# A change to a kernel

A Trainium2 kernel in raw Bass. Each change is traced through the code before it is run; then its result is given, and at the end why.

## The inputs

From the reference program:

~~~python
D_MODEL = 1024
BATCH = 1
SEQ = 512
DEPTH = 1
CTX_LEN = 256
GRID_W = 64
D_MIX = D_MODEL
D_ATTN = D_MIX // 2
D_CONV = D_MIX - D_ATTN
HEAD_DIM = 64
N_Q_HEADS = D_ATTN // HEAD_DIM
N_KV_HEADS = 2
GROUP = N_Q_HEADS // N_KV_HEADS
ROPE_AXIS_DIM = HEAD_DIM // 2
ROPE_THETA = 10000.0
Q_BLOCK = 128
CONV_WIDTH = 31
CONV_PAD = (CONV_WIDTH - 1) // 2
EPS = 1e-6
Q_LO, Q_HI = 0, D_ATTN
K_LO, K_HI = Q_HI, Q_HI + N_KV_HEADS * HEAD_DIM
V_LO, V_HI = K_HI, K_HI + N_KV_HEADS * HEAD_DIM
ZA_LO, ZA_HI = V_HI, V_HI + D_ATTN
GLU_LO, GLU_HI = ZA_HI, ZA_HI + 2 * D_CONV
ZC_LO, ZC_HI = GLU_HI, GLU_HI + D_CONV
D_IN = ZC_HI
DEPTH_2 = 2
BLOCK_Q = 128
LN_EPS = 1e-5
N_SB_HEADS = D_MODEL // (2 * HEAD_DIM)
N_DSA_HEADS = D_MODEL // (2 * HEAD_DIM)
N_IDX_HEADS = 4
IDX_DIM = 64
DSA_TOPK_MAX = 256
N_DIFF_HEADS = D_MODEL // (2 * HEAD_DIM)
DIFF_DIM = HEAD_DIM
D_FF = ((-(-8 * D_MODEL // 3)) + 255) // 256 * 256
SB_W = N_SB_HEADS * HEAD_DIM
DSA_W = N_DSA_HEADS * HEAD_DIM
def setup_inputs(seed=0):
    out = dict(first_inputs(seed))
    for name, value in second_inputs(seed + 1).items():
        if name != "x":
            out[name + "_2"] = value
    return out
def setup_inputs(seed=0):
    import zlib
    import numpy as np
    out = dict(_drawn_inputs(seed))
    spreads = {}
    factors = {'ctx': 3.462,
     'b_mod': 3.222,
     'norm_w': 3.027,
     'q_norm_w': 8.0,
     'k_norm_w': 8.0,
     'conv_b': 7.337,
     'conv_ln_w': 4.039,
     'conv_ln_b': 8.0,
     'b_pw': 6.151,
     'b_mod_2': 3.605,
     'lam_q1_2': 5.914,
     'lam_k1_2': 4.616,
     'lam_q2_2': 4.326,
     'lam_k2_2': 8.0,
     'subln_g_2': 23.225}
    for name, (base, spread) in spreads.items():
        noise = np.random.default_rng([zlib.crc32(name.encode()), seed]).standard_normal(out[name].shape)
        drawn = base * np.exp(spread * noise) if base else spread * noise
        out[name] = jnp.asarray(drawn.astype(out[name].dtype))
    for name, factor in factors.items():
        out[name] = (out[name] * factor).astype(out[name].dtype)
    return out
~~~

## The kernel

This version passes the check below. Parts that the changes do not touch are left out, as marked.

~~~python
from contextlib import ExitStack
import numpy as np
import concourse.bass as bass
from concourse import mybir
ALU = mybir.AluOpType
ACT = mybir.ActivationFunctionType
AX = mybir.AxisListType
F32 = mybir.dt.float32
F32R = mybir.dt.float32r
BF16 = mybir.dt.bfloat16
I32 = mybir.dt.int32
P = 128
SEQ, CTX, D = 512, 256, 1024
TT, CT, KT = SEQ // P, CTX // P, D // P
HD = 64
NH, NKV = 8, 2
# ... lines 17 to 50 left out
ZOFF = (0, 512, 1024, 896)
# ... lines 52 to 78 left out
ROWS = (3, 0, 2, 1)
# ... lines 80 to 89 left out
def program(nc, t, out):
    ctx = ExitStack()
    with ctx:
        def sb(name, shape, dt=F32):
            return ctx.enter_context(nc.sbuf_tensor(name, shape, dt))
        def sem(name):
            return ctx.enter_context(nc.semaphore(name))
        xT = sb("xT", [P, KT, SEQ])
        with ExitStack() as o:
            sqd, spd = [o.enter_context(nc.sbuf_tensor(n, [P, KT, SEQ], F32)) for n in ("sqd", "spd")]
        uH = sb("uH", [P, KT, SEQ], F32R)
        uL = sb("uL", [P, KT, SEQ], F32R)
# ... lines 102 to 112 left out
        tmp = sb("tmp", [P, 2, SEQ])
# ... lines 114 to 128 left out
        wT4 = [[w[:, s, 0:4 * WCOL].rearrange("p (k n) -> p k n", k=4) for s in range(2)] for w in (wraw, whi, wlo)]
        wide = [[w[:, s, :].rearrange("p (k n) -> p k n", k=4) for s in range(2)] for w in (wraw, whi, wlo)]
        pair = [acc[:, 2 * p:2 * p + 2, :].rearrange("p a n -> p (a n)") for p in range(2)]
        fmx, fsum, finv = small[:, 216:224], small[:, 224:232], small[:, 232:240]
        oTp = [X[:, 0, :], X[:, 1, :], X[:, 2, :], modp[:, :]]
        scS = small[:, 0:8]
        scC = small[:, 8:16]
        ssq = small[:, 16:22]
        rstd = small[:, 22:28]
        qss = small[:, 32:76]
        qrs = small[:, 76:120]
        nmx = small[:, 120:152]
        rsum = small[:, 152:184]
        rinv = small[:, 184:216]
        ones1 = small[:, 242:243]
        eps1, eps2 = small[:, 240:241], small[:, 241:242]
        vec_in, x_in, ctx_in, tab_in, out_sem = sem("vec_in"), sem("x_in"), sem("ctx_in"), sem("tab_in"), sem("out_sem")
        w_landed = [sem("w_landed0"), sem("w_landed1")]
        m_landed = [sem("m_landed0"), sem("m_landed1")]
        m_first = [sem(f"m_first{i}") for i in range(4)]
        hi_done, lo_done, chunk_done = sem("hi_done"), sem("lo_done"), sem("chunk_done")
        acc_read = [sem("acc_read0"), sem("acc_read1")]
        consts, vecT, cols_rd, cpad_rd = sem("consts"), sem("vecT"), sem("cols_rd"), sem("cpad_rd")
        tick_done, mrow_rd, msum_rd, modT, mod_rd = sem("tick_done"), sem("mrow_rd"), sem("msum_rd"), sem("modT"), sem("mod_rd")
        ssq_rd, rin_rd, rstd_rd, xn_rd, sc_rd = sem("ssq_rd"), sem("rin_rd"), sem("rstd_rd"), sem("xn_rd"), sem("sc_rd")
        xjob, x_read = sem("xjob"), sem("x_read")
        u_tmp, u_hi, u_lo = sem("u_tmp"), sem("u_hi"), sem("u_lo")
        ctx_read, sq_rd, qv_rd, qrs_rd, rope_rd = sem("ctx_read"), sem("sq_rd"), sem("qv_rd"), sem("qrs_rd"), sem("rope_rd")
        qkT, qk_hi, qk_lo, kz_rd = sem("qkT"), sem("qk_hi"), sem("qk_lo"), sem("kz_rd")
        s_rd, mx_rd, p_rd, t_rd, pt_rd, pv_rd, o_rd = [sem(n) for n in ("s_rd", "mx_rd", "p_rd", "t_rd", "pt_rd", "pv_rd", "o_rd")]
        conv_rd, cmean, cd_rd, csq_rd, cvar, crs, ct_rd = [sem(n) for n in (
            "conv_rd", "cmean", "cd_rd", "csq_rd", "cvar", "crs", "ct_rd")]
        oT = sem("oT")
        ax_rd, ang_rd, sin_rd, odd_in = sem("ax_rd"), sem("ang_rd"), sem("sin_rd"), sem("odd_in")
# ... lines 163 to 170 stand in the diff
        ln_mean, ln_d, ln_sq, ln_var, ln_rs, ln_t = [sem(n) for n in (
            "ln_mean", "ln_d", "ln_sq", "ln_var", "ln_rs", "ln_t")]
        ln_pre, ln_m4, ln_sh, ln_pair, ln_six, ln_row, ln_v, ln_far, half_done = [sem(n) for n in (
            "ln_pre", "ln_m4", "ln_sh", "ln_pair", "ln_six", "ln_row", "ln_v", "ln_far", "half_done")]
        h_hi, h_lo = sem("h_hi"), sem("h_lo")
        lam_rd, fs_rd, fmx_rd, fp_rd, fa_rd, ft_rd, fpv_rd, fo_rd, fo_half = [sem(n) for n in (
            "lam_rd", "fs_rd", "fmx_rd", "fp_rd", "fa_rd", "ft_rd", "fpv_rd", "fo_rd", "fo_half")]
        odd_tile, odd_vrp, ob_rd, osq_rd, osum_rd, fac_rd, fo_last = [sem(n) for n in (
            "odd_tile", "odd_vrp", "ob_rd", "osq_rd", "osum_rd", "fac_rd", "fo_last")]
        dq_rd, dinv_rd, fp2_rd, wsc_rd, kn_rd = sem("dq_rd"), sem("dinv_rd"), sem("fp2_rd"), sem("wsc_rd"), sem("kn_rd")
        fpt_rd = [sem("fpt_rd0"), sem("fpt_rd1")]
        sln_sq, sln_v, sln_rs = sem("sln_sq"), sem("sln_v"), sem("sln_rs")
        fin_T, fin_v, fin_a = sem("fin_T"), sem("fin_v"), sem("fin_a")
        vch, ach, gch = sem("vector_chain"), sem("scalar_chain"), sem("gpsimd_chain")
        b1 = ExitStack()
        def s1(name, shape, dt=F32):
            return b1.enter_context(nc.sbuf_tensor(name, shape, dt))
        def overlay(specs):
            with ExitStack() as o:
                return [o.enter_context(nc.sbuf_tensor(name, shape, dt)) for name, shape, dt in specs]
        xtok, ctok, xn = overlay([("xtok", [P, TT, D], F32), ("ctok", [P, CT, D], F32), ("xn", [P, TT, D], F32)])
        sq, = overlay([("pad_sq", [P, 8192], F32), ("sq", [P, 2816], F32)])[1:]
        sqt, sqk = sq[:, 0:2048], sq[:, 2048:2816]
        kdup, = overlay([("pad_kd", [P, 8192 + 1536], F32), ("kdup", [P, 6, 2, 2, HD], F32)])[1:]
        sgt, = overlay([("pad_sg", [P, 8192], F32), ("sgt", [P, 2, SEQ], F32)])[1:]
        sz = s1("sz", [P, 8, SEQ])
        qH = s1("qH", [P, 4, SEQ], F32R)
        qL = s1("qL", [P, 4, SEQ], F32R)
        ptb = s1("ptb", [P, 2, 768])
        ptT = s1("ptT", [P, 2, 768])
        mfirst, = overlay([("mfirst", [P, 4, 2, GW], F32)])
        gt, = overlay([("gt", [P, 4, 256], F32)])
        ucH = s1("ucH", [P, KT, CTX], F32R)
        ucL = s1("ucL", [P, KT, CTX], F32R)
        flatH, flatL = (w[:, :, :].rearrange("p k n -> p (k n)") for w in (ucH, ucL))
        kH, kL = (w[:, :, :].rearrange("p k n -> p (k n)")[:, 0:3072].rearrange("p (e g n) -> p e g n", e=2, g=2)
                  for w in (uH, uL))
        yH, yL = (w.rearrange("p (k n) -> p k n", k=4) for w in (flatH, flatL))
        utp = s1("utp", [P, 4, SEQ + 2 * PAD])
        vr1, cwr = overlay([("vr1", [P, 3, P], F32), ("cwr", [P, 512], F32)])
        cy = s1("cy", [P, 4, SEQ])
        qtok = s1("qtok", [P, TT, 512])
        kvt = s1("kvt", [P, 6, 256])
        b1.close()
        e2 = ExitStack()
        def s2(name, shape, dt=F32):
            return e2.enter_context(nc.sbuf_tensor(name, shape, dt))
        T0 = s2("T0", [P, TT, EVEN])
        kid = s2("kid", [P, TT, 2, HD])
        kdd = s2("kdd", [P, TT, 2, HD])
        score = s2("score", [P, 3, SEQ])
        work = s2("work", [P, 3, SEQ])
        ptd = s2("ptd", [P, 2, SEQ])
        ge, = overlay([("ge", [P, 4, 256], F32)])
        ptdT = s2("ptdT", [P, 2, SEQ])
        Mk = s2("Mk", [P, 3, SEQ], BF16)
        wsc = s2("wsc", [P, TT, 4])
        smask = s2("smask", [P, P], BF16)
        negtri = s2("negtri", [P, P])
        negone = s2("negone", [P, P])
        m8 = s2("m8", [P, 3, 8])
        cnt = s2("cnt", [P, 3, 2])
# ... lines 233 to 240 stand in the diff
        hH, hL = overlay([("hH", [P, 22, SEQ], F32R), ("hL", [P, 22, SEQ], F32R)])
        o2 = ExitStack()
        def s3(name, shape, dt=F32):
            return o2.enter_context(nc.sbuf_tensor(name, shape, dt))
        T1 = s3("T1", [P, TT, 3 * D])
        pdf = s3("pdf", [P, 2, 2, SEQ])
        pdT = s3("pdT", [P, 2, SEQ])
        qkH = s3("qkH", [P, 2, 2, SEQ], F32R)
        qkL = s3("qkL", [P, 2, 2, SEQ], F32R)
        got = s3("got", [P, 4, 256])
        outb = s3("outb", [P, 2, 512])
        osq = s3("osq", [P, 512])
        subg = s3("subg", [P, P])
        lv = s3("lv", [P, 4, HD])
        o2.close()
        w_in, w_out, w_pw = t["w_in"][0], t["w_out"][0], t["w_pw"][0]
        k_lo, v_hi, za, glu, zc = 512, 768, 768, 1280, 2304
        def cut(w, c0, n=WCOL):
            return w[:, c0:c0 + n].rearrange("(k p) n -> p k n", p=P)
        sources = []
        for j in range(2):
            sources += [cut(w_in, glu + 512 + WCOL * j), cut(w_in, glu + WCOL * j)]
        sources += [cut(w_in, WCOL * j) for j in range(2)] + [cut(w_in, k_lo)]
        sources += [cut(w_in, za + WCOL * j) for j in range(2)] + [cut(w_in, zc + WCOL * j) for j in range(2)]
        sources += [cut(w_pw, WCOL * j) for j in range(2)]
        sources += [cut(w_out, WCOL * j) for j in range(4)]
        even, odd = t["w_in_even_2"][0], t["w_in_odd_2"][0]
        sources += [cut(even, WCOL * j, min(WCOL, EVEN - WCOL * j)) for j in EORD]
        sources += [cut(t["w_out_even_2"][0], WCOL * j) for j in range(4)]
        N_UP = {0: len(sources), 1: len(sources) + 34 + 16}
        N_DN = {l: N_UP[l] + 22 for l in range(2)}
        N_ODD = N_DN[0] + 12
        A_DN = {0: N_DN[0], 1: N_DN[1] - 8}
# ... lines 274 to 338 left out
        def _(sp):
            def load_chunk(n):
# ... lines 341 to 343 left out
                if N_ODD <= n < N_ODD + 12:
                    w = 512 // len(src)
                    for c, part in src:
                        sp.dma_start(wide[0][n % 2][:, :, w * c:w * c + w], part).then_inc(w_landed[n % 2], 16)
# ... lines 348 to 436 left out
        def _(pool):
# ... lines 438 to 462 left out
            for tt in range(TT):
                link(g.tensor_tensor(qv[:, tt], qv[:, tt],
                                     qrs[:, tt * NH:tt * NH + NH].unsqueeze(2).to_broadcast([P, NH, HD]), ALU.mult))
                link(g.tensor_tensor(qv[:, tt], qv[:, tt],
                                     qkw[:, 0:1, :].to_broadcast([P, NH, HD]), ALU.mult))
            pool.wait_ge(kn_rd, 1)
            for tt in range(TT):
                for heads, src, dsts in ((2, kvt[:, 2 + tt, 0:P], [0, 1]), (NH, qtok[:, tt], None)):
# ... lines 471 to 480 left out
                    if dsts is None:
                        link(g.tensor_tensor(one, tm[0], tm[1], ALU.subtract))
                        link(g.tensor_tensor(two, tm[2], tm[3], ALU.add))
                    else:
                        for e in dsts:
                            d = kdup[:, 2 + tt, :, e, :].rearrange("p h (a z f) -> p h a z f", a=2, z=2)
                            link(g.tensor_tensor(d[:, :, :, 0, :], tm[0], tm[1], ALU.subtract))
# ... lines 488 to 500 left out
            def turn_heads(src, heads, tm_, tt, out2=None, sem_=None, count=0):
# ... lines 502 to 509 left out
                for o1, o2_ in ([(one, two)] if out2 is None else [(out2[:, e, 0:32].unsqueeze(1), out2[:, e, 32:64].unsqueeze(1)) for e in range(2)]):
                    link(g.tensor_tensor(o1, tm[0], tm[1], ALU.subtract))
# ... lines 512 to 549 left out
            link(g.memset(negtri[:], -1.0))
            g.affine_select(out=negtri[:], in_=negtri[:], compare_op=ALU.is_ge, fill=0.0, base=0,
                            pattern=[[-1, P]], channel_multiplier=1)
            g.memset(negone[:], -1.0)
            link(g.memset(smask[:], 0.0))
            g.affine_select(out=smask[:], in_=smask[:], compare_op=ALU.is_gt, fill=BIG, base=0,
                            pattern=[[1, P]], channel_multiplier=-1).then_inc(rp_rd, 1)
            pool.wait_ge(rp_rd, 1)
# ... lines 558 to 568 left out
            for tt in range(TT):
                turn_heads(T0[:, tt, DSQ:DSK], NH, ge, tt, sem_=dq_rd)
# ... lines 571 to 573 left out
            def far_half(L, a):
# ... lines 575 to 590 left out
                for x in range(4, 8):
                    g.tensor_tensor(xT[:, x], xT[:, x], spare(L, 1), ALU.subtract).then_inc(ln_far, 1)
# ... lines 593 to 599 left out
            def turn_pair(r):
                odd_out(pool, PAIR_PIECE[r], range(4))
                for tt in range(TT):
# ... lines 603 to 612 left out
                    link(g.tensor_tensor(one, tm[0], tm[1], ALU.subtract))
# ... lines 614 to 632 left out
            for h in range(3, NH - 1):
# ... lines 634 to 637 left out
        def _(pe):
# ... lines 639 to 730 left out
            def by_token(o, n, nt, xh, xl, ncol=WCOL, turn=None, u0=None):
# ... lines 732 to 734 left out
                for i, (tt, k) in enumerate(steps):
# ... lines 736 to 742 left out
                    mm(oo, xh[:, k, xs], h, start=(k == 0 and (u0 is None or tt % 2 == 0)), stop=False,
                       skip_group_check=u0 is not None)
                    mm(oo, xh[:, k, xs], l, start=False, stop=False, skip_group_check=u0 is not None)
                    last = mm(oo, xl[:, k, xs], h, start=False, stop=(k == KT - 1), skip_group_check=u0 is not None)
# ... lines 747 to 814 left out
            NS = 4 * NH
# ... lines 816 to 829 left out
            pe.wait_ge(o_rd, NH)
# ... lines 831 to 848 left out
            for e in range(10):
# ... lines 850 to 855 left out
                if e == 4:
                    pe.wait_ge(rp_rd, 1)
# ... lines 858 to 861 left out
                            last = tr(X[:, j, tt * P:tt * P + P], src, ident[:])
                        last.then_inc(ixT, 1)
                if e == 5:
                    pe.wait_ge(ix_lo, 3)
                    for i in range(12):
                        q, h = i // 4 + 1, i % 4
                        if i >= 3:
                            pe.wait_ge(ixr_rd, i - 2)
                        o, w = X[:, i % 3, 0:(q + 1) * P], slice(0, (q + 1) * P)
                        q_h, q_l = ixH[:, h // 2, q * P:q * P + P], ixL[:, h // 2, q * P:q * P + P]
                        mm(o, q_h, izH[:, h % 2, w], start=True, stop=False)
                        mm(o, q_h, izL[:, h % 2, w], start=False, stop=False)
                        mm(o, q_l, izH[:, h % 2, w], start=False, stop=True).then_inc(ixs_rd, 1)
            def sb_job(j):
                c0 = (SBQ, SBK)[j % 2] + (j // 2) * P
                if j >= 2:
                    pe.wait_ge(job_lo, j)
                for tt in range(TT):
                    last = tr(ps[:, 6 if j == 1 else 7, tt * P:tt * P + P], T0[:, tt, c0:c0 + P], ident[:])
                last.then_inc(jobT, 1)
            def region(h):
                return ps[:, 3 * (h % 2):3 * (h % 2) + 3, :].rearrange("p b n -> p (b n)")
            def sb_scores(h):
                z, sl, e = region(h), 4 * ((h // 2) % 2), h % 2
                pe.wait_ge(job_lo, 2 * (h // 2) + 2)
                if h >= 2:
                    pe.wait_ge(wgt_rd, h - 1)
                for kt in range(4):
                    w = SEQ - kt * P
                    o = z[:, ZOFF[kt]:ZOFF[kt] + w]
                    ks, qs = slice(kt * P, kt * P + P), slice(kt * P, SEQ)
                    mm(o, uH[:, sl + 1 + e, ks], uH[:, sl, qs], start=(kt != 3), stop=False, skip_group_check=True)
                    mm(o, uH[:, sl + 1 + e, ks], uL[:, sl, qs], start=False, stop=False, skip_group_check=True)
                    mm(o, uL[:, sl + 1 + e, ks], uH[:, sl, qs], start=False, stop=False, skip_group_check=True)
# ... lines 896 to 909 stand in the diff
                if h >= 1:
                    pe.wait_ge(so_rd, h)
                for q in range(TT):
                    for kt in range(q + 1):
                        o0 = ZOFF[kt] + (q - kt) * P
                        last = mm(ps[:, 6, q * HD:q * HD + HD], spt[:, h % 2, o0:o0 + P],
                                  T0[:, kt, SBV + h * HD:SBV + h * HD + HD], start=(kt == 0), stop=(kt == q))
                last.then_inc(sv_rd, 1)
            def dsa_job(j):
                pe.wait_ge(job_lo, j)
                if j == 9:
                    pe.wait_ge(dq_rd, TT)
                for tt in range(TT):
                    src = kdd[:, tt].rearrange("p e d -> p (e d)") if j == 8 else \
                        T0[:, tt, DSQ + (j - 9) * P:DSQ + (j - 9) * P + P]
                    last = tr(ps[:, 7 if j < 10 else 3, tt * P:tt * P + P], src, ident[:])
                last.then_inc(jobT, 1)
            acc_gone(pe, NC1 + 9)
            acc_gone(pe, NC1 + 8)
            pe.wait_ge(mod_rd, TURNS[9] + 1)
            sb_job(0)
            sb_job(1)
            pe.wait_ge(zero_rd, 8)
            sb_scores(0)
            sb_scores(1)
            sb_job(2)
            for h in range(NH):
                sb_suffix(h)
                if h % 2 == 0 and h + 3 < NH:
                    sb_job(h + 3)
                if h >= 1:
                    sb_values(h - 1)
                if h + 2 < NH:
                    sb_scores(h + 2)
                if h % 2 == 1 and h + 3 < NH:
# ... lines 945 to 978 left out
            pe.wait_ge(wgt_rd, NH - 1)
# ... lines 980 to 982 left out
            sb_values(NH - 1)
            pe.wait_ge(so_rd, NH)
# ... lines 985 to 1024 left out
            pe.wait_ge(do_rd, NH)
# ... lines 1026 to 1028 left out
            def feed_forward(l):
                n0, a0 = N_UP[l], use_of(N_UP[l])
                with pe.Fori(0, 11) as i:
                    for e in range(2):
# ... lines 1033 to 1036 left out
                        for s_ in range(2 * KT):
                            if s_ == KT and e == 0 and l == 0:
# ... lines 1039 to 1041 left out
                            k, m = (s_ // 2, s_ % 2) if e == 0 else (s_ % KT, s_ // KT)
# ... lines 1043 to 1063 left out
            def odd_half(n):
# ... lines 1065 to 1070 left out
                for s_ in range(16):
                    tt, k = (s_ % 4, s_ // 4) if p == 0 else (s_ // 4, s_ % 4)
# ... lines 1073 to 1082 left out
                    if s_ == 15:
# ... lines 1084 to 1096 left out
            def diff_scores(i):
                h, q = i // 4, ROWS[i % 4]
# ... lines 1099 to 1119 left out
            def diff_turn(i):
# ... lines 1121 to 1126 left out
                for c in range(ROWS[i % 4] + 1):
                    last = tr(ps[:, p_bank(i), c * P:c * P + P], pdf[:, i % 2, 0, c * P:c * P + P], ident[:])
                last.then_inc(ft_rd, 1)
            def diff_values(i):
                h, q = i // 4, ROWS[i % 4]
# ... lines 1132 to 1182 left out
        def _(act):
# ... lines 1184 to 1190 left out
            A(cols[:], X[:, 0, 0:NCOL], ACT.Copy).then_inc(cols_rd, 1)
# ... lines 1192 to 1196 left out
            def split_high(n):
# ... lines 1198 to 1200 left out
                A(whi[:, n % 2, :], wraw[:, n % 2, :], ACT.Copy).then_inc(hi_done, 1)
            def copy_group(g):
# ... lines 1203 to 1207 left out
                A(mrow[:], sums_bank(g)[:, 0:P], ACT.Copy).then_inc(mrow_rd, 1)
            def high(i, dst):
                act.wait_ge(u_tmp, i + 1)
                A(dst, tmp[:, i % 2, 0:dst.shape[-1]], ACT.Copy).then_inc(u_hi, 1)
# ... lines 1212 to 1223 left out
            for tt in range(6):
                src = xtok[:, tt] if tt < 4 else ctok[:, tt - 4]
                A(xn[:, tt] if tt < 4 else ctok[:, tt - 4], src, ACT.Copy, scale=rstd[:, tt:tt + 1]).then_inc(xn_rd, 1)
# ... lines 1227 to 1233 left out
            for n in range(N_PW):
# ... lines 1235 to 1239 left out
                elif N_Q <= n < N_KV:
                    c0 = WCOL * (n - N_Q)
                    A(qtok[:, 0:2, c0:c0 + WCOL], pair[n % 2][:, 0:512].rearrange("p (t n) -> p t n", t=2),
                      ACT.Copy).then_inc(acc_read[n % 2], 1)
                elif n == N_KV:
                    A(kvt[:, 2:4, :], pair[n % 2][:, 0:512].rearrange("p (t n) -> p t n", t=2),
                      ACT.Copy).then_inc(acc_read[n % 2], 1)
                    A(kvt[:, 0:2, :], X[:, 0, :].rearrange("p (t n) -> p t n", t=2), ACT.Copy).then_inc(ctx_read, 1)
# ... lines 1248 to 1267 left out
            for j in range(6):
                act.wait_ge(qkT, j + 1)
                if j < 4:
                    A(qH[:, j], X[:, j % 2, :], ACT.Copy).then_inc(qk_hi, 1)
                else:
                    src = key_banks(j)
                    A(kH[0:HD, 0, j - 4], src[0:HD], ACT.Copy)
                    A(kH[HD:P, 1, j - 4], src[HD:P], ACT.Copy).then_inc(qk_hi, 1)
            NS = 4 * NH
# ... lines 1277 to 1282 left out
            def move(i):
# ... lines 1284 to 1286 left out
                A(ptT[:, i % 2, :], X[:, 0:2, :].rearrange("p a n -> p (a n)")[:, 0:768], ACT.Copy).then_inc(pt_rd, 1)
# ... lines 1288 to 1301 left out
            A(utp[:, 0, 0:SEQ], acc[:, 1, :], ACT.Ln, scale=2.0, bias=eps1).then_inc(crs, 1)
            act.wait_ge(crs, 1)
            A(utp[:, 0, 0:SEQ], utp[:, 0, 0:SEQ], ACT.Exp, scale=-0.5).then_inc(crs, 1)
# ... lines 1305 to 1326 left out
            for i in range(8):
                high(U_B2 + i, uH[:, i])
                A(xT[:, i], xT[:, i], ACT.Copy, scale=ALPHA).then_inc(ax_rd, 1)
            for e in range(10):
# ... lines 1331 to 1334 left out
                A(T0[:, 0:2, c0:c0 + w], pair[n % 2][:, 0:512].rearrange("p (t n) -> p t n", t=2)[:, :, 0:w],
                  ACT.Copy).then_inc(acc_read[n % 2], 1)
                if e < 9:
                    split_high(n + 2)
                if e == 4:
                    for j in range(3):
                        act.wait_ge(ixT, j + 1)
                        if j < 2:
                            A(ixH[:, j], X[:, j, :], ACT.Copy, scale=0.125).then_inc(ix_hi, 1)
                        else:
                            A(izH[0:HD, 0], X[0:HD, j, :], ACT.Copy)
                            A(izH[HD:P, 1], X[HD:P, j, :], ACT.Copy).then_inc(ix_hi, 1)
                if e == 5:
                    for i in range(12):
                        w = (i // 4 + 2) * P
                        act.wait_ge(ixs_rd, i + 1)
                        if i >= 2:
                            act.wait_ge(ix_acc, i - 1)
                        A(ixr[:, i % 2, 0:w], X[:, i % 3, 0:w], ACT.Relu).then_inc(ixr_rd, 1)
            def job_high(j, sl, bank, keys):
                act.wait_ge(jobT, j + 1)
                if keys:
                    A(uH[0:HD, sl + 1], ps[0:HD, bank, :], ACT.Copy)
                    A(uH[HD:P, sl + 2], ps[HD:P, bank, :], ACT.Copy).then_inc(job_hi, 1)
                else:
                    A(uH[:, sl], ps[:, bank, :], ACT.Copy, scale=0.125).then_inc(job_hi, 1)
            def sb_high(j):
                p = j // 2
                if j == 0:
                    act.wait_ge(chunk_done, NC1 + 10)
                if p >= 2:
                    act.wait_ge(z_rd, 2 * p - 2)
                job_high(j, 4 * (p % 2), 6 if j == 1 else 7, j % 2 == 1)
            nc.scalar.preload_act_table_set(LOG_EXP)
            def sb_softplus(h):
                w = zw[:, h % 2]
                act.wait_ge(zmin_rd, h + 1)
                A(w, w, ACT.Exp).then_inc(zexp_rd, 1)
                act.wait_ge(zexp_rd, h + 1)
                A(w, w, ACT.Ln, bias=1.0).then_inc(zln_rd, 1)
            def region(h):
# ... lines 1376 to 1390 stand in the diff
                    sb_high(h + 3)
                if h in (5, 6):
                    act.wait_ge(z_rd, h + 1)
                    job_high(h + 3, 0, 7, h == 5)
            def dsa_high(p):
                if p >= 2:
                    act.wait_ge(ds_rd, 8 * p - 8)
                job_high(9 + p, 4 * (p % 2), 3, False)
            def dsa_exps(i):
                w = (i % 4 + 1) * P
                act.wait_ge(dmx_rd, i + 1)
                if i >= 2:
                    act.wait_ge(dt_rd, i - 1)
                A(ptd[:, i % 2, 0:w], ps[:, i % 3, 0:w], ACT.Exp, bias=nmx[:, i:i + 1],
                  accum_out=rsum[:, i:i + 1]).then_inc(dp_rd, 1)
            def dsa_move(i):
                w = (i % 4 + 1) * P
                act.wait_ge(dt_rd, i + 1)
                if i >= 2:
                    act.wait_ge(dpv_rd, i - 1)
                A(ptdT[:, i % 2, 0:w], ps[:, 4 + i % 2, 0:w], ACT.Copy).then_inc(dpt_rd[i % 2], 1)
            dsa_exps(0)
            dsa_exps(1)
            for i in range(NS):
                if i % 2:
                    dsa_move(i)
                if i % 8 == 2 and i // 8 + 1 < 4:
                    dsa_high(i // 8 + 1)
                if i + 2 < NS:
                    dsa_exps(i + 2)
            def mixer_high(l, ks=range(KT)):
                for k in ks:
                    act.wait_ge(aoT, 8 * l + k + 1)
                    A(uH[:, k], X[:, k % 3, :], ACT.Copy).then_inc(ao_hi, 1)
# ... lines 1425 to 1431 left out
            def mean_row(L):
                act.wait_ge(ln_mean, L + 1)
                A(spare(L, 1), X[:, 0, :], ACT.Copy).then_inc(ln_row, 1)
# ... lines 1435 to 1466 left out
            def feed_forward(l):
                n0, a0 = N_UP[l], use_of(N_UP[l])
                with act.Fori(0, 11) as i:
# ... lines 1470 to 1474 left out
                    A(whi[:, p, :], wraw[:, p, :], ACT.Copy).then_inc(hi_done, 1)
# ... lines 1476 to 1478 left out
                    A(whi[:, p, :], wraw[:, p, :], ACT.Copy).then_inc(hi_done, 1)
                    act.wait_ge(acc_read[(a0 + 1) % 2], 2 * i + acc_count(a0 + 1))
                    A(hH[:, :, :].rearrange("p k n -> p (k n)")[:, bass.ds(i * 1024, 1024)],
                      tmp[:, :, :].rearrange("p k n -> p (k n)"), ACT.Copy).then_inc(h_hi, 1)
# ... lines 1483 to 1498 left out
            def odd_tile_out(p, tt):
# ... lines 1500 to 1510 left out
                A(T1[:, tt, c0:c0 + 512], acc[:, tt, :], ACT.Copy).then_inc(acc_read[0], 1)
# ... lines 1512 to 1514 left out
            def diff_high(h, e, bank):
# ... lines 1516 to 1518 left out
                A(qkH[:, h % 2, e], ps[:, bank, :], ACT.Copy, scale=1.0 if e else 0.125).then_inc(job_hi, 1)
            def diff_exps(i):
                w = (ROWS[i % 4] + 1) * P
# ... lines 1522 to 1524 left out
                for c in range(2):
                    A(pdf[:, i % 2, c, 0:w], ps[:, s_bank(i) + c, 0:w], ACT.Exp, bias=fmx[:, 2 * (i % 4) + c:2 * (i % 4) + c + 1],
                      accum_out=rsum[:, i - i % 4 + ROWS[i % 4]:i - i % 4 + ROWS[i % 4] + 1] if c == 0 else fsum[:, i % 4:i % 4 + 1]).then_inc(fp2_rd if c == 0 else fp_rd, 1)
            def diff_move(i):
                w = (ROWS[i % 4] + 1) * P
# ... lines 1530 to 1532 left out
                A(pdT[:, i % 2, 0:w], ps[:, p_bank(i), 0:w], ACT.Copy).then_inc(fpt_rd[i % 2], 1)
            def diff_copy(h):
# ... lines 1535 to 1537 left out
                A(outb[:, h % 2, :], ps[:, 7, :], ACT.Copy).then_inc(ob_rd, 1)
# ... lines 1539 to 1584 left out
            diff_copy(NH - 1)
            diff_square(NH - 1)
            mixer_high(1, range(3))
            mixer_high(1, range(3, 5))
            diff_root(NH - 1)
# ... lines 1590 to 1594 left out
            for tt in range(2, TT):
                act.wait_ge(fin_T, 4 + tt + 1)
                A(otok[:, tt, 512:D], ps[:, 2 * tt + 1, :], ACT.Copy).then_inc(fin_a, 1)
        @block.vector
        def _(dve):
# ... lines 1600 to 1605 left out
            def split_low(n):
                dve.wait_ge(hi_done, n + 1)
                V.tensor_tensor(wlo[:, n % 2, :], wraw[:, n % 2, :], whi[:, n % 2, :].bitcast(F32),
                                ALU.subtract).then_inc(lo_done, 1)
# ... lines 1610 to 1619 left out
            def low(i, dst, hi):
                dve.wait_ge(u_hi, i + 1)
                V.tensor_tensor(dst, tmp[:, i % 2, 0:dst.shape[-1]], hi.bitcast(F32), ALU.subtract).then_inc(u_lo, 1)
# ... lines 1623 to 1639 left out
            def modulate(i):
                f, c, w = i + 8, i // 8, SEQ if i < 8 else CTX
# ... lines 1642 to 1652 left out
            def tap(q):
                j, k = q // TAPS, q % TAPS
                w = cols[:, VCW + q:VCW + q + 1]
                if k == 0:
                    link(V.tensor_scalar(cy[:, j], utp[:, j, 0:SEQ], w, cols[:, VCB + j:VCB + j + 1], ALU.mult, ALU.add))
                elif k < TAPS - 1:
                    link(V.scalar_tensor_tensor(cy[:, j], utp[:, j, k:k + SEQ], w, cy[:, j], ALU.mult, ALU.add))
                else:
                    V.scalar_tensor_tensor(cy[:, j], utp[:, j, k:k + SEQ], w, cy[:, j], ALU.mult, ALU.add)\
                        .then_inc(conv_rd, 1)
            TG = 12
            for n in range(N_PW):
                if n in (2, 4):
                    group_columns(3 + n // 2)
                if n in (1, 3):
# ... lines 1668 to 1670 left out
                    V.tensor_tensor(utp[:, 2 * j:2 * j + 2, PAD:PAD + SEQ], acc[:, 2 * (n % 2):2 * (n % 2) + 2, :],
# ... lines 1672 to 1714 left out
            for j in range(6):
                dve.wait_ge(qk_hi, j + 1)
                if j < 4:
                    V.tensor_tensor(qL[:, j], X[:, j % 2, :], qH[:, j].bitcast(F32), ALU.subtract).then_inc(qk_lo, 1)
                else:
                    src = key_banks(j)
                    V.tensor_tensor(kL[0:HD, 0, j - 4], src[0:HD], kH[0:HD, 0, j - 4].bitcast(F32), ALU.subtract)
                    V.tensor_tensor(kL[HD:P, 1, j - 4], src[HD:P], kH[HD:P, 1, j - 4].bitcast(F32),
                                    ALU.subtract).then_inc(qk_lo, 1)
            NS = 4 * NH
# ... lines 1725 to 1746 left out
            head_out(NH - 1)
# ... lines 1748 to 1750 left out
            vr = utp[:, 0, 0:SEQ]
# ... lines 1752 to 1816 left out
            def sum_group(g_):
                dve.wait_ge(modT, g_)
                for kt in range(KT):
                    k = 4 * g_ + kt // 2
                    dve.wait_ge(m_landed[k % 2], 16 * ((k - 16) // 2 + 1))
                    w, c = mraw[:, k % 2, kt % 2, :], cpad[:, kt, 2:3]
                    if kt == 0:
                        V.tensor_scalar(msum[:], w, c, None, ALU.mult).then_inc(msum_rd, 1)
                    else:
                        dve.wait_ge(msum_rd, msum_at(g_) + kt)
                        V.scalar_tensor_tensor(msum[:], w, c, msum[:], ALU.mult, ALU.add).then_inc(msum_rd, 1)
            def topk(r_):
                q, k = r_ // 16, r_ % 16
                w = (q + 2) * P
                src = score if k == 0 else work
                link(V.max(m8[:, q], src[:, q, 0:w]))
                if k < 15:
                    link(V.match_replace(work[:, q, 0:w], m8[:, q], src[:, q, 0:w], LOWEST))
                else:
                    select(q)
# ... lines 1837 to 1846 left out
            for e in range(10):
# ... lines 1848 to 1862 left out
                if e == 4:
                    for j in range(3):
                        dve.wait_ge(ix_hi, j + 1)
                        if j < 2:
                            V.scalar_tensor_tensor(ixL[:, j], X[:, j, :], 0.125, ixH[:, j].bitcast(F32),
                                                   ALU.mult, ALU.subtract).then_inc(ix_lo, 1)
                        else:
                            V.tensor_tensor(izL[0:HD, 0], X[0:HD, j, :], izH[0:HD, 0].bitcast(F32), ALU.subtract)
                            V.tensor_tensor(izL[HD:P, 1], X[HD:P, j, :], izH[HD:P, 1].bitcast(F32),
                                            ALU.subtract).then_inc(ix_lo, 1)
                if e == 5:
                    dve.wait_ge(wsc_rd, 1)
                    for i in range(12):
                        q, h = i // 4, i % 4
                        w = (q + 2) * P
                        dve.wait_ge(ixr_rd, i + 1)
                        if i:
                            dve.wait_ge(ix_acc, i)
                        sc_, wc = score[:, q, 0:w], wsc[:, q + 1, h:h + 1]
                        if h == 0:
                            V.tensor_scalar(sc_, ixr[:, i % 2, 0:w], wc, None, ALU.mult).then_inc(ix_acc, 1)
                        else:
                            V.scalar_tensor_tensor(sc_, ixr[:, i % 2, 0:w], wc, sc_, ALU.mult, ALU.add).then_inc(ix_acc, 1)
                    dve.wait_ge(ix_acc, 12)
                    for q in range(3):
                        d = score[:, q, (q + 1) * P:(q + 2) * P]
                        link(V.tensor_tensor(d, d, cmask[:], ALU.add))
                if 6 <= e < 9:
                    for r_ in range(*((0, 8), (8, 14), (14, 18))[e - 6]):
                        topk(r_)
            def job_low(j, sl, bank, keys):
                dve.wait_ge(job_hi, j + 1)
                if keys:
                    V.tensor_tensor(uL[0:HD, sl + 1], ps[0:HD, bank, :], uH[0:HD, sl + 1].bitcast(F32), ALU.subtract)
                    V.tensor_tensor(uL[HD:P, sl + 2], ps[HD:P, bank, :], uH[HD:P, sl + 2].bitcast(F32),
                                    ALU.subtract).then_inc(job_lo, 1)
                else:
                    V.scalar_tensor_tensor(uL[:, sl], ps[:, bank, :], 0.125, uH[:, sl].bitcast(F32),
                                           ALU.mult, ALU.subtract).then_inc(job_lo, 1)
            def sb_low(j):
                job_low(j, 4 * (j // 2 % 2), 6 if j == 1 else 7, j % 2 == 1)
            def region(h):
                return ps[:, 3 * (h % 2):3 * (h % 2) + 3, :].rearrange("p b n -> p (b n)")[:, 0:1280]
# ... lines 1906 to 1918 stand in the diff
                    .then_inc(so_rd, 1)
            sb_low(0)
            sb_low(1)
            split_low(NC1 + 11)
            sb_min(0)
# ... lines 1924 to 1930 stand in the diff
                    sb_low(h + 3)
                if h + 1 < NH:
                    sb_max(h + 1)
                if h + 2 < NH:
                    sb_min(h + 2)
                if h % 2 == 1 and h + 3 < NH:
# ... lines 1937 to 1942 stand in the diff
                    topk(r_)
# ... lines 1944 to 1954 stand in the diff
                V.tensor_copy(ptdT[:, i % 2, 0:w], ps[:, 4 + i % 2, 0:w]).then_inc(dpt_rd[i % 2], 1)
            def dsa_out(h):
                dve.wait_ge(dpv_rd, 4 * h + 4)
                link(V.reciprocal(rinv[:, 4 * h:4 * h + 4], rsum[:, 4 * h:4 * h + 4]))
                V.tensor_tensor(T0[:, :, 512 + h * HD:512 + h * HD + HD],
                                ps[:, 6 + h % 2, 0:256].rearrange("p (t d) -> p t d", t=4),
                                rinv[:, 4 * h:4 * h + 4].unsqueeze(2).to_broadcast([P, 4, HD]), ALU.mult).then_inc(do_rd, 1)
            dsa_max(0)
            dsa_max(1)
            sb_out(NH - 1)
            for i in range(NS):
                if i % 2 == 0:
                    dsa_move(i)
                if i % 8 == 2 and i // 8 + 1 < 4:
                    dsa_low(i // 8 + 1)
                if i + 2 < NS:
                    dsa_max(i + 2)
                if i >= 4 and i % 4 == 1:
                    dsa_out(i // 4 - 1)
            dsa_out(NH - 1)
            def mixer_low(l, ks=range(KT)):
                for k in ks:
                    dve.wait_ge(ao_hi, 8 * l + k + 1)
                    V.tensor_tensor(uL[:, k], X[:, k % 3, :], uH[:, k].bitcast(F32), ALU.subtract).then_inc(ao_lo, 1)
            def fold(L):
                l = L // 2
                gain = cols[:, (VLMG, VLFG)[L % 2] + 8 * l:(VLMG, VLFG)[L % 2] + 8 * l + 8]
                bias = cols[:, (VLMB, VLFB)[L % 2] + 8 * l:(VLMB, VLFB)[L % 2] + 8 * l + 8]
                f = [fcol[:, L, i] for i in range(4)]
                if L < 3:
                    sc_, sh = (mod(l, 4), mod(l, 3)) if L % 2 == 0 else (mod(1, 1), mod(1, 0))
                    link(V.scalar_tensor_tensor(f[0], sc_, 1.0, gain, ALU.add, ALU.mult))
                    link(V.scalar_tensor_tensor(f[1], sc_, 1.0, bias, ALU.add, ALU.mult))
                    link(V.tensor_tensor(f[1], f[1], sh, ALU.add))
# ... lines 1989 to 2033 left out
            def norm(L, n):
# ... lines 2035 to 2037 left out
                for x in range(4):
                    if x == 1:
                        dve.wait_ge(ln_var, L + 1)
                        V.tensor_tensor(var, X[:, 1, :], sq, ALU.subtract).then_inc(ln_v, 1)
                    V.tensor_tensor(xT[:, x], xT[:, x], row, ALU.subtract).then_inc(ln_t, 1)
# ... lines 2043 to 2063 left out
            def feed_forward(l):
# ... lines 2065 to 2069 left out
                with dve.Fori(0, 11) as i:
# ... lines 2071 to 2076 left out
                    V.tensor_tensor(wlo[:, p, :], wraw[:, p, :], whi[:, p, :].bitcast(F32), ALU.subtract).then_inc(lo_done, 1)
# ... lines 2078 to 2083 left out
                    V.tensor_tensor(wlo[:, p, :], wraw[:, p, :], whi[:, p, :].bitcast(F32), ALU.subtract).then_inc(lo_done, 1)
                    dve.wait_ge(h_hi, i + (11 * l + 1))
                    fl = [w[:, :, :].rearrange("p k n -> p (k n)")[:, bass.ds(i * 1024, 1024)] for w in (hL, hH)]
                    V.tensor_tensor(fl[0], tmp[:, :, :].rearrange("p k n -> p (k n)"), fl[1].bitcast(F32),
                                    ALU.subtract).then_inc(h_lo, 1)
# ... lines 2089 to 2124 left out
            def odd_low(e, half):
                n = N_ODD + e + 2
                c = slice(1024 * half, 1024 * half + 1024)
                if half == 0:
                    dve.wait_ge(hi_done, n + 1)
                    V.tensor_tensor(wlo[:, n % 2, c], wraw[:, n % 2, c], whi[:, n % 2, c].bitcast(F32), ALU.subtract)
                else:
                    V.tensor_tensor(wlo[:, n % 2, c], wraw[:, n % 2, c], whi[:, n % 2, c].bitcast(F32),
                                    ALU.subtract).then_inc(lo_done, 1)
            def turn_pair(r, tt):
# ... lines 2135 to 2143 left out
                V.tensor_tensor(one, tm[0], tm[1], ALU.subtract)
                V.tensor_tensor(two, tm[2], tm[3], ALU.add).then_inc(odd_vrp, 1)
                dve.wait_ge(odd_vrp, 1 + sum(len(TURN_DVE[p]) for p in range(r)) + TURN_DVE[r].index(tt))
            def diff_low(h, e, bank):
                dve.wait_ge(job_hi, 13 + 2 * h + e + 1)
                if e:
                    V.tensor_tensor(qkL[:, h % 2, e], ps[:, bank, :], qkH[:, h % 2, e].bitcast(F32),
                                    ALU.subtract).then_inc(job_lo, 1)
                else:
                    V.scalar_tensor_tensor(qkL[:, h % 2, e], ps[:, bank, :], 0.125, qkH[:, h % 2, e].bitcast(F32),
                                           ALU.mult, ALU.subtract).then_inc(job_lo, 1)
            def diff_max(i):
                w = (ROWS[i % 4] + 1) * P
# ... lines 2157 to 2161 left out
            def diff_combine(i):
                w = (ROWS[i % 4] + 1) * P
# ... lines 2164 to 2167 left out
                at = i - i % 4 + ROWS[i % 4]
# ... lines 2169 to 2196 left out
            link(V.tensor_tensor(lam[:, 2:3], lam[:, 1:2], lam[:, 0:1], ALU.subtract))
# ... lines 2198 to 2234 left out
            head_mean(NH - 1)
            mixer_low(1, range(2, 5))
            head_factor(NH - 1)
            o = outb[:, 1, :].rearrange("p (t n) -> p t n", t=TT)
            f = nmx[:, 4 * NH - 4:4 * NH].unsqueeze(2).to_broadcast([P, TT, P])
            dve.wait_ge(fac_rd, NH)
# ... lines 2241 to 2256 left out
def shape_tables():
    tok = np.arange(SEQ, dtype=np.float32)
# ... lines 2259 to 2264 left out
def kernel(**inputs):
# ... lines 2266 to 2276 left out
    out = nc.dram_tensor("out_0_dram", (1, SEQ, D), _mybir.dt.float32, kind="ExternalOutput").ap()
# ... lines 2278 to 2280 left out
~~~

## The check

Each version is built for the chip and then run in the instruction-level simulator with its race detector on. The run must end, and the outputs must be finite and agree with the reference within bounds. A version can fail by a data race, a semaphore race, a deadlock, NaN or inf, wrong values, a read of memory that it has not written, or a refusal by the build. The simulator fills memory that was never written with NaN and refuses most reads of bytes that still belong to an earlier tile. The race detector takes semaphore waits and drains, with what follows from them, as order. Queue order serves between TensorE's matmuls and transposes, except in the row-tile case below; on another engine it does not order a compute instruction's write after an earlier compute instruction's read, whatever the distance. It also counts as data races, when nothing orders them, two engines on one PSUM bank and 32-partition quadrant, reads included; two matmuls from different row tiles of one tiling mode into one bank and quadrant; and two Pool instructions in which different Q7 cores both read or both write the same 16 partitions, the cores being counted from each operand's start partition. A wait on an engine's compute instruction covers its earlier compute instructions. Most reads of SBUF or PSUM bytes last written under another tensor's name are refused, padding included.

## Change 1, to the kernel above

~~~diff
--- before.py
+++ after.py
@@ -163,8 +163,8 @@
         rp_rd, odd_rp, zero_rd, ixT, ix_hi, ix_lo, ixs_rd, ixr_rd, ix_acc, msk_rd = [sem(n) for n in (
             "rp_rd", "odd_rp", "zero_rd", "ixT", "ix_hi", "ix_lo", "ixs_rd", "ixr_rd", "ix_acc", "msk_rd")]
         jobT, job_hi, job_lo = sem("jobT"), sem("job_hi"), sem("job_lo")
-        z_rd, zmin_rd, zexp_rd, zln_rd, sp_rd, arg_rd, wgt_rd, sv_rd, so_rd = [sem(n) for n in (
-            "z_rd", "zmin_rd", "zexp_rd", "zln_rd", "sp_rd", "arg_rd", "wgt_rd", "sv_rd", "so_rd")]
+        z_rd, zmin_rd, zexp_rd, zln_rd, sp_rd, arg_rd, wgt_rd, sv_rd, so_rd, sph_rd, spl_rd, tri_rd = [sem(n) for n in (
+            "z_rd", "zmin_rd", "zexp_rd", "zln_rd", "sp_rd", "arg_rd", "wgt_rd", "sv_rd", "so_rd", "sph_rd", "spl_rd", "tri_rd")]
         ds_rd, dmx_rd, dp_rd, dt_rd, dpv_rd, do_rd = [sem(n) for n in ("ds_rd", "dmx_rd", "dp_rd", "dt_rd", "dpv_rd", "do_rd")]
         dpt_rd = [sem("dpt_rd0"), sem("dpt_rd1")]
         aoT, ao_hi, ao_lo = sem("aoT"), sem("ao_hi"), sem("ao_lo")
@@ -233,8 +233,11 @@
         ixr, = overlay([("ixr", [P, 2, SEQ], F32)])
         ixH, ixL, izH, izL = overlay([("pad_iz", [P, 1024], F32)] + [(n, [P, 2, SEQ], F32R) for n in
                                                                      ("ixH", "ixL", "izH", "izL")])[1:]
+        spH, spL = overlay([("spH", [P, 2, 1280], F32R), ("spL", [P, 2, 1280], F32R)])
         zw = s2("zw", [P, 2, 1280])
         spt = s2("spt", [P, 2, 1280])
+        rtri = s2("rtri", [P, P], F32R)
+        rone = s2("rone", [P, P], F32R)
         e2.close()
         otok, = overlay([("otok", [P, TT, D], F32)])
         sqs, = overlay([("sqs", [P, KT + 4, SEQ], F32)])
@@ -896,14 +899,18 @@
                     last = mm(o[:, 0:P], identB[:], smask[:], start=False, stop=True, skip_group_check=True)
                 last.then_inc(z_rd, 1)
             def sb_suffix(h):
-                z, s_ = region(h), spt[:, h % 2]
-                pe.wait_ge(sp_rd, h + 1)
-                for kt in range(4):
-                    for k2 in range(kt, 4):
-                        w = SEQ - k2 * P
-                        o0 = ZOFF[kt] + (k2 - kt) * P
-                        last = mm(z[:, o0:o0 + w], negtri[:] if k2 == kt else negone[:], s_[:, ZOFF[k2]:ZOFF[k2] + w],
-                                  start=False, stop=True, skip_group_check=True)
+                z = region(h)
+                if h == 0:
+                    pe.wait_ge(tri_rd, 1)
+                for part in range(2):
+                    s_ = (spH, spL)[part][:, h % 2]
+                    pe.wait_ge((sph_rd, spl_rd)[part], h + 1)
+                    for kt in range(4):
+                        for k2 in range(kt, 4):
+                            w = SEQ - k2 * P
+                            o0 = ZOFF[kt] + (k2 - kt) * P
+                            last = mm(z[:, o0:o0 + w], rtri[:] if k2 == kt else rone[:], s_[:, ZOFF[k2]:ZOFF[k2] + w],
+                                      start=False, stop=(part == 1), skip_group_check=True)
                 last.then_inc(arg_rd, 1)
             def sb_values(h):
                 pe.wait_ge(wgt_rd, h + 1)
@@ -1376,15 +1383,24 @@
                 return ps[:, 3 * (h % 2):3 * (h % 2) + 3, :].rearrange("p b n -> p (b n)")[:, 0:1280]
             sb_high(0)
             sb_high(1)
+            act.wait_ge(rp_rd, 1)
+            A(rtri[:], negtri[:], ACT.Copy)
+            A(rone[:], negone[:], ACT.Copy).then_inc(tri_rd, 1)
             split_high(NC1 + 11)
             sb_softplus(0)
             sb_softplus(1)
             sb_high(2)
+            def sb_part(h):
+                act.wait_ge(sp_rd, h + 1)
+                A(spH[:, h % 2], spt[:, h % 2], ACT.Copy).then_inc(sph_rd, 1)
+            sb_part(0)
             for h in range(NH):
                 act.wait_ge(arg_rd, h + 1)
                 A(spt[:, h % 2], region(h), ACT.Exp).then_inc(wgt_rd, 1)
                 if h % 2 == 0 and h + 3 < NH:
                     sb_high(h + 3)
+                if h + 1 < NH:
+                    sb_part(h + 1)
                 if h + 2 < NH:
                     sb_softplus(h + 2)
                 if h % 2 == 1 and h + 3 < NH:
@@ -1906,13 +1922,16 @@
             def sb_min(h):
                 dve.wait_ge(z_rd, h + 1)
                 if h >= 2:
-                    dve.wait_ge(sp_rd, h - 1)
+                    dve.wait_ge(arg_rd, h - 1)
                 V.tensor_scalar(zw[:, h % 2], region(h), 40.0, None, ALU.min).then_inc(zmin_rd, 1)
             def sb_max(h):
                 dve.wait_ge(zln_rd, h + 1)
                 if h >= 2:
                     dve.wait_ge(sv_rd, h - 1)
                 V.tensor_tensor(spt[:, h % 2], region(h), zw[:, h % 2], ALU.max).then_inc(sp_rd, 1)
+            def sb_rest(h):
+                dve.wait_ge(sph_rd, h + 1)
+                V.tensor_tensor(spL[:, h % 2], spt[:, h % 2], spH[:, h % 2].bitcast(F32), ALU.subtract).then_inc(spl_rd, 1)
             def sb_out(h):
                 dve.wait_ge(sv_rd, h + 1)
                 V.tensor_copy(T0[:, :, h * HD:h * HD + HD], ps[:, 6, 0:256].rearrange("p (t d) -> p t d", t=4))\
@@ -1924,7 +1943,9 @@
             sb_min(1)
             sb_low(2)
             sb_max(0)
-            for r_ in range(18, 26):
+            topk(18)
+            sb_rest(0)
+            for r_ in range(19, 26):
                 topk(r_)
             for h in range(NH):
                 if h % 2 == 0 and h + 3 < NH:
@@ -1937,6 +1958,8 @@
                     sb_low(h + 3)
                 if h in (5, 6):
                     job_low(h + 3, 0, 7, h == 5)
+                if h + 1 < NH:
+                    sb_rest(h + 1)
                 if h >= 1:
                     sb_out(h - 1)
                 for r_ in range(26 + 3 * h + (h > 0), min(30 + 3 * h, 48)):
@@ -1944,11 +1967,11 @@
             def dsa_low(p):
                 job_low(9 + p, 4 * (p % 2), 3, False)
             def dsa_max(i):
-                w = (ROWS[i % 4] + 1) * P
+                w = (i % 4 + 1) * P
                 dve.wait_ge(ds_rd, i + 1)
                 V.tensor_reduce(nmx[:, i:i + 1], ps[:, i % 3, 0:w], AX.X, ALU.max, negate=True).then_inc(dmx_rd, 1)
             def dsa_move(i):
-                w = (ROWS[i % 4] + 1) * P
+                w = (i % 4 + 1) * P
                 dve.wait_ge(dt_rd, i + 1)
                 if i >= 2:
                     dve.wait_ge(dpv_rd, i - 1)
~~~

### Trace

1. The hunks, in order.
 - Semaphores `sph_rd`, `spl_rd` and `tri_rd` are added.
 - An overlay of `spH`, `spL` ([P, 2, 1280] F32R) is placed just before `zw` and `spt`. New `rtri`, `rone` ([P, P] F32R) follow `spt`.
 - PE `sb_suffix` runs two passes over `spH`, then `spL`, with `rtri`/`rone` as stationary operands.
 - ACT copies `negtri`/`negone` into `rtri`/`rone` and gains `sb_part`.
 - DVE `sb_min` waits on `arg_rd` instead of `sp_rd`, and `sb_rest` is new.
 - `sb_rest(0)` goes after `topk(18)`, and `sb_rest(h + 1)` goes into the head loop.
 - `dsa_max` and `dsa_move` take width `(i % 4 + 1) * P`.

2. Addresses. `overlay` closes its stack on return, so `zw` starts where `spH` starts. Each is 2*1280*4 = 10240 bytes, so `spH` equals `zw` slot for slot and `spL` equals `spt`. `pad_iz` plus the four index tensors take 4096 + 4*4096 = 20480 bytes, the same end as `spt`. Thus `rtri` and `rone` begin beyond the index tensors and add 1024 bytes to this block. Taking EVEN near 2500, the block ends near 90.6 KB. The first block's printed tensors reach 92,640 bytes (through `kvt`), so the peak does not appear to move.

3. Does `rtri` land on live bytes? By that sum it lies under `kvt`, whose attention reads come before block 2. ACT writes it after `sb_high(0)`, which has waited `chunk_done` for `NC1 + 10`, a PE count far past the attention. The later tenant (`hL`) comes after PE has finished the suffixes and values. The alias closes here as far as printed lines go.

4. Source of `rtri`: `act.wait_ge(rp_rd, 1)`. That increment sits on the smask `affine_select`, which follows the negtri select and the negone memset on Pool; the wait covers them. `tri_rd` rises on the second copy, and PE waits for it at h = 0. The values -1 and 0 survive F32R exactly.

5. Life of slot 0 at h = 0.
 - `sb_min(0)` writes `zw`; ACT applies Exp and Ln in place.
 - `sb_max(0)` waits `zln_rd` 1, reads `zw`, writes `spt`, and `sp_rd` becomes 1.
 - `sb_part(0)` waits `sp_rd` 1, reads `spt`, and writes `spH` over the dead `zw`; `sph_rd` becomes 1.
 - `sb_rest(0)` waits `sph_rd` 1 and writes `spL` over `spt`, in place and with identical addressing; `spl_rd` becomes 1.
 - PE reads `spH` after `sph_rd` 1 and `spL` after `spl_rd` 1; `arg_rd` becomes 1.
 - `Exp` then writes all 1280 columns of `spt`, which `sb_values(0)` reads.
 At every read the last writer wrote under the name being read. The Trainium skill says DVE program order alone does not make a same-engine read-after-write safe; the chain `sp_rd`, ACT, `sph_rd` orders `sb_max` before `sb_rest`.

6. Does the next tenant of the slot come too early? `sb_min(2)` waits `arg_rd` 1, so PE has read `spH[0]`. Before that `spl_rd` 1 covers DVE's read of `spH`, and `sph_rd` 1 covers ACT's write. The old `sp_rd` wait protected `sb_max(0)`'s read of `zw`; `arg_rd` implies it. `sb_max(2)` waits `sv_rd` 1: PE has then read `Exp`'s output and, earlier on its queue, `spL[0]`. At h = 7 `sb_max` waits `sv_rd` 6 and `sb_min` waits `arg_rd` 6, the same relations for slot 1.

7. Could the stronger `sb_min` wait make a cycle? Trip h = 0: DVE runs `sb_low(3)`, `sb_max(1)`, then `sb_min(2)` needing `arg_rd` 1, which needs only `sph_rd` 1 and `spl_rd` 1, both posted before the loop. `sb_min(2)` also needs `z_rd` 3. PE reaches `sb_scores(2)` after `sb_job(3)`, needing `job_lo` 4 from `sb_low(3)` and `wgt_rd` 1 from `Exp(0)`. ACT runs `Exp(0)`, `sb_high(3)`, `sb_part(1)` needing `sp_rd` 2 from `sb_max(1)`, then `sb_softplus(2)`. No loop there.

8. Middle trip h = 3. DVE: `sb_max(4)` needs `zln_rd` 5 (ACT trip 2) and `sv_rd` 3 (`sb_values(2)`, after suffix 3). Suffix 3 needs `spl_rd` 4, from `sb_rest(3)` in DVE trip 2. `sb_min(5)` needs `arg_rd` 4 and scores 5. Then `sb_low(6)` needs `sb_high(6)`, which ACT issues after `sb_part(4)` and `sb_softplus(5)`; both feeders precede it on DVE. PE issues `sb_job(6)` after `sb_scores(5)`. Finally `sb_rest(4)` releases suffix 4. Free of cycles.

9. Last trips. At h = 5 and 6 `job_low(h + 3)` precedes `sb_rest(h + 1)`, so the matching `dsa_job` must be issued before suffix h + 1. The PE lines placing it are left out; ACT and DVE both handle it in trip h. At h = 6 `sb_rest(7)` needs `sb_part(7)`, which comes before ACT's `job_high(9)`. At h = 7 nothing new runs, and suffix 7 has its parts. The prologue holds too: `sb_part(0)` follows `sb_high(2)`, which needs only `sb_job(2)`, already issued before PE's suffix 0.

10. PSUM. For kt = 0 the outputs run from k2*128 to 512, for kt = 1 from 512 to 896, kt = 2 from 1024 to 1280, and kt = 3 covers 896 to 1024. Every matmul stays in one bank. All use `start=False`, so no `first_mm` clears bits, and columns already written by the scores accumulate, as the Trainium skill's PSUM page states. DVE's readers of `region(h)` finish before `sp_rd`, which precedes suffix h. ACT's `Exp` waits `arg_rd`. `sb_part` and `sb_rest` touch SBUF only, so no new bank pairing appears.

11. Values. `spH` rounds `spt` to F32R and `spL` holds the remainder, so two products with -1 restore the softplus sum to nearly fp32. The four ZOFF ranges cover 0 to 1280, so no unwritten column is split. Both operands are F32R, as in the existing scores.

12. `dsa_max` widths. At i = 0, 1, 2, 3 the old widths were 512, 128, 384, 256; the new ones are 128, 256, 384, 512. ACT's `dsa_exps` and `dsa_move` already use `(i % 4 + 1) * P`, and `dsa_out` maps `rinv[4h + t]` to token tile t. The PE widths are left out, but the new DVE widths agree with every printed partner.

13. Semaphores: the printed names come to about 150 with the three added. Each new one has a single incrementing engine, and the waits rise one per head.

14. Forecast: the version should pass. The riskiest access is the in-place `spL` write over `spt`, with `spH` over `zw`; `sph_rd`, `spl_rd` and `dve.wait_ge(arg_rd, h - 1)` close it. What remains is the unseen place of `dsa_job`.

Verdict before the run: it passes the check (chance of passing: 87 in 100).

### Result

The version passed the check. It also gave the right result on a Trainium2 chip.

## Why change 1 passed

A near version deadlocked:

~~~text
DeadlockException: Deadlock detected!
simulate(): machine quiescent with 19 timeline(s) still parked — deadlock:
  core 0 I-1040: parked on SemWait { wait: SyncWait { sync_type: semaphore, id: 125, ant_name: Some("modT"), wait_mode: sem_ge_imm, wait_value: Some(18), wait_reg: None }, receive_overhead_ns: 35 }
  core 0 I-11566: parked on SemWait { wait: SyncWait { sync_type: semaphore, id: 176, ant_name: Some("job_hi"), wait_mode: sem_ge_imm, wait_value: Some(4), wait_reg: None }, receive_overhead_ns: 7 }
[cut]
~~~

From that version to this one:

~~~diff
--- before.py
+++ after.py
@@ -1398,8 +1398,8 @@
                 act.wait_ge(arg_rd, h + 1)
                 A(spt[:, h % 2], region(h), ACT.Exp).then_inc(wgt_rd, 1)
+                if h % 2 == 0 and h + 3 < NH:
+                    sb_high(h + 3)
                 if h + 1 < NH:
                     sb_part(h + 1)
-                if h % 2 == 0 and h + 3 < NH:
-                    sb_high(h + 3)
                 if h + 2 < NH:
                     sb_softplus(h + 2)
~~~

The place most easily broken is the ACT order in trip h = 0. DVE runs `sb_low(h + 3)` before `sb_max(h + 1)`: `sb_low(3)` waits `job_hi` 4, posted by `sb_high(3)`, and only then does `sb_max(1)` raise `sp_rd` to 2, which `sb_part(1)` awaits.

The passing code puts `sb_high(h + 3)` ahead of `sb_part(h + 1)`, so `job_hi` reaches 4 before ACT blocks on `sp_rd`.

The near version reverses these lines. ACT waits in `sb_part(1)` for `sp_rd` 2 while DVE waits in `sb_low(3)` for `job_hi` 4. The message shows I-11566 parked on `job_hi` with wait value 4, which matches `dve.wait_ge(job_hi, j + 1)` at j = 3. The ACT partner on `sp_rd` is likely; its line is cut. The `modT` waiter is not identified by the printed lines.

The rule comes from the code: each engine issues in order, so a wait must not stand before the instruction that its producer needs. The overlays also hold: `dve.wait_ge(arg_rd, h - 1)` keeps the next `zw` write behind PE's read of `spH`.

The trace in hindsight. The forecast was right. Step 7 decided it: "ACT runs `Exp(0)`, `sb_high(3)`, `sb_part(1)`" against DVE's `sb_low(3)`, `sb_max(1)`, though it did not mark that order as the critical one.

Step 7 is false in "needs only `sph_rd` 1 and `spl_rd` 1": `sb_suffix(0)` also waits `tri_rd` 1, posted in ACT's prologue. Step 13 is false in "the waits rise one per head" for `tri_rd`, which has one wait, at value 1.

Step 2 assumed EVEN. Steps 8, 9 and 12 rested on left-out PE lines (the place of `sb_job(6)` and `dsa_job`, the score widths). The passing run settles these doubts for the simulator, and the right chip result agrees.

To carry over. When a new cross-engine wait is added inside an interleaved loop, list each engine's order for one trip and check that every post the partner needs before its producing instruction stands ahead of the new wait.
